# A change to a kernel

A Trainium2 kernel in raw Bass. Each change is traced through the code before it is run; then its result is given, and at the end why.

## The inputs

From the reference program:

~~~python
D_MODEL = 1024
BATCH = 1
SEQ = 512
DEPTH = 1
DEC_BATCH = 8
DEC_SEQ = 1
PAST_LEN = 4096
PAGE_SIZE = 128
D_RNN = D_MODEL
RG_BLOCKS = 16
RG_BW = D_RNN // RG_BLOCKS
CONV_W = 4
RG_C = 8.0
GLA_HEADS = 4
GLA_DK = D_MODEL // 2
GLA_DV = D_MODEL
GLA_DKH = GLA_DK // GLA_HEADS
GLA_DVH = GLA_DV // GLA_HEADS
GLA_RANK = 16
GLA_TAU = 16.0
GLA_CHUNK = 64
N_GROUPS = 4
EXP_PER_GROUP = 8
N_EXPERTS = N_GROUPS * EXP_PER_GROUP
D_EXPERT = 512
TOP_K = 2
MOE_BLOCK = 128
ALPHA = (2.0 * DEPTH) ** 0.25
BETA = (8.0 * DEPTH) ** -0.25
LN_EPS = 1e-5
RMS_EPS = 1e-6
N_IN = 2 * D_RNN + 2 * GLA_DK + 2 * GLA_DV + GLA_RANK + 2 * D_MODEL
kernel_name = 'hawk_gla_hiermoe_deepnorm_adaln_step'
F32 = jnp.float32
~~~

The reference program's inputs, by name, type and shape:

~~~text
x_prompt: float32 [1, 512, 1024]
x_sample: float32 [8, 1, 1024]
state_conv: float32 [1, 8, 3, 1024]
state_rglru: float32 [1, 8, 1024]
state_gla: float32 [1, 8, 4, 128, 256]
c_prompt: float32 [1, 1024]
c_sample: float32 [8, 1024]
w_mod: float32 [1, 1024, 6144]
b_mod: float32 [1, 6144]
w_in: float32 [1, 1024, 7184]
b_in: float32 [1, 7184]
conv_w: float32 [1, 4, 1024]
conv_b: float32 [1, 1024]
rg_wa: float32 [1, 16, 64, 64]
rg_ba: float32 [1, 1024]
rg_wx: float32 [1, 16, 64, 64]
rg_bx: float32 [1, 1024]
rg_lambda: float32 [1, 1024]
gla_wa2: float32 [1, 16, 512]
gla_ba: float32 [1, 512]
gla_norm_g: float32 [1, 256]
p_a: float32 [1, 1024, 1024]
p_b: float32 [1, 1024, 1024]
w_o: float32 [1, 1024, 1024]
ln1_g: float32 [1, 1024]
ln1_b: float32 [1, 1024]
w_grp: float32 [1, 1024, 4]
b_grp: float32 [1, 4]
w_exp: float32 [1, 1024, 32]
b_exp: float32 [1, 32]
we_gate: float32 [1, 32, 1024, 512]
we_up: float32 [1, 32, 1024, 512]
we_down: float32 [1, 32, 512, 1024]
ln2_g: float32 [1, 1024]
ln2_b: float32 [1, 1024]
~~~

## The kernel

This version passes the check below. Parts that the changes do not touch are left out, as marked.

~~~python
from contextlib import ExitStack
import concourse.bass as bass
from concourse import mybir
F32 = mybir.dt.float32
I32 = mybir.dt.int32
ACT = mybir.ActivationFunctionType
ALU = mybir.AluOpType
AX = mybir.AxisListType.X
P = 128
D = 1024
KD = D // P
T = 512
NS = 8
NT = T + NS
HALF = NT // 2
TILES = 5
ORDER = (4, 0, 1, 2, 3)
LAST_ORDER = (4, 0, 1, 2, 3)
CONV = 4
HEADS = 4
DKH = 128
DVH = 256
# ... lines 23 to 28 stand in the diff
NE = NG * EPG
DE = 512
CAP = 32
QT = P // CAP
QD = D // QT
SLOTS = 3
SLOT_KEYS = SLOTS + 1
PAIRS = 2 * NT
NBLK = 64
TW = NBLK + 4
RUN = 4
OOB = 1 << 18
UNITS = ((0, 3, 4), (1, 2, 6), (7, 8, 5))
ALPHA = 2.0 ** 0.25
LN_EPS = 1e-5
RMS_EPS = 1e-6
BIG = 1e30
MAX = 3.4e38
WT = KD * 512
BLOCKS = (("q", 0), ("k", 0), ("ga", 1), ("gb", 0), ("gb", 1), ("pa", 0), ("pa", 1), ("pb", 0), ("pb", 1))
MERGES = 2
PRODUCTS = 7
ONE, SIX, FIVE, TWO, SEVEN, THREE, FOUR = range(1, PRODUCTS + 1)
AFTER_PA = PRODUCTS * 7
AFTER_PB = PRODUCTS * 9
R_C = 0
R_CONVST = 9
R_H0 = 33
R_CONVW = 41
# ... lines 58 to 61 left out
R_BIN = 49
R_MISC = 56
ROWS = 57
EARLY_MOD = 4
LATE_MOD = {("rx", 1): 4, ("rx", 3): 5, ("ry", 1): 6, ("ry", 3): 7, ("rx", 5): 8, ("rx", 7): 9, ("ry", 5): 10, ("ry", 7): 11}
def plan_jobs():
# ... lines 68 to 77 left out
    jobs += [("al", 0)] + [("la", c) for c in range(HEADS)]
# ... lines 79 to 114 left out
def build(nc, t, outs):
    (y_prompt, y_sample, new_conv_p, new_rg_p, new_gla_p, new_conv_s, new_rg_s, new_gla_s) = outs
    hf_dram = nc.dram_tensor("hf_scratch", (NT, D), F32, kind="Internal").ap()
# ... lines 118 to 120 left out
    with ExitStack() as ctx:
        def sem(name):
            return ctx.enter_context(nc.semaphore(name))
        MEM = 53100
        mem = ctx.enter_context(nc.sbuf_tensor("mem", [P, MEM], F32))
        ps = ctx.enter_context(nc.psum_tensor("ps", [P, 8, 512], F32))
# ... lines 127 to 137 left out
        B = 3 * WT
        hT = area(B, KD, NT)
        O = area(B + 4160, KD, NT)
# ... lines 141 to 146 left out
        G = area(6 * WT, KD, NT)
        A0 = 6 * WT + 6144
        A = area(A0, KD, NT)
        Q = area(A0 + 4160, KD, NT)
# ... lines 151 to 153 left out
        Z = area(Z0, KD, NT)
        L = area(Z0, HEADS, NT)
        K2 = area(Z0 + 2080, HEADS, NT)
        EX = area(TB, HEADS, NT)
        rg = {n: [area(Z0 + (2 * i + j) * NT, NT) for j in range(2)]
              for i, n in enumerate(("xc", "r", "i", "a"))}
        rg["th"] = [area(TB + j * NT, NT) for j in range(2)]
        rg["sq"] = [area(TB + (2 + j) * NT, NT) for j in range(2)]
        o_tok = area(B + 4160, NCH, 2 * DVH)
        S = [area(Z0, HEADS, DVH), area(Z0 + 1040, HEADS, DVH)]
        kout_tok = area(Z0 + 2080, 4, 512)
        st = [area(TB + 1024 * j, HEADS, DVH) for j in range(2)]
        vb = area(TB + 2560, HEADS, DVH)
        attm = [area(TB + 2048 + 256 * j, HEADS, CH) for j in range(2)]
        bias_v = area(TB + 2560, D)
        squared = area(TB + 3584, DVH)
        GE = 6 * WT + KD * NT
        qz = area(GE, NS, HEADS * 32)
# ... lines 172 to 218 left out
        fp = keep(KD, ROWS)
        cs = keep(KD, 9)
        modT = keep(16, 9)
        alpha_w = keep(KD, RANK)
# ... lines 223 to 228 left out
        ela = keep(HEADS, NS)
        dec = keep(HEADS, NCH)
        bt = keep(HEADS, NCH)
# ... lines 232 to 238 left out
        wa2 = area(2 * WT + 2048, 512)
        al = area(2 * WT + 2560, NT)
        scan_mask = area(2 * WT + 3080, NT)
# ... lines 242 to 245 left out
        last_sum = keep(4, HALF)
        Z0_pairs = area(Z0, 4, 2 * NT)
        rhs_sum = [area(TB + 1040 * j, 4, HALF) for j in range(3)] + [last_sum]
        early_lhs = [v_samp.rearrange("p (k n) -> p k n", k=4), last_sum.rearrange("p k n -> p (k n)")[:, 0:1024]
                     .rearrange("p (k n) -> p k n", k=4)] + [Z0_pairs[:, :, 256 * j:256 * j + 256] for j in range(2)]
        early_rhs = [area(TB + 3584 + 1040 * j, 4, HALF) for j in range(2)] + [area(B + 4160 + 1040 * j, 4, HALF) for j in range(2)]
        assert TB + 3584 + 2080 <= 6 * WT + 2048
        u2 = keep(2, HALF)
        c22 = area(TB + 3120, 2, HALF)
        part = v_samp[:, 0:2 * HALF].rearrange("p (j n) -> p j n", j=2)
# ... lines 256 to 275 left out
        earlier = rtmp(4, NE)
# ... lines 277 to 282 left out
        row = rtmp(3)
        turns = rtmp(10)
        place_no = rtmp(CAP)
        at = rtmp(TILES, 2)
# ... lines 287 to 310 left out
        pack_in = sem("pack_in")
        rows_in = [sem(f"rows_in{i}") for i in range(TILES)]
        early_in = [sem(f"early_in{k}") for k in range(KD)]
        early_done = sem("early_done")
        bmod_in = sem("bmod_in")
        mod_w_in = sem("mod_w_in")
        mod_ready = sem("mod_ready")
        small_in = sem("small_in")
        bd_in = sem("bd_in")
        consts = sem("consts")
        pool_step = sem("pool_step")
        act_step = sem("act_step")
        dve_step = sem("dve_step")
        xn_ready = sem("xn_ready")
        rstd_q = sem("rstd_q")
        rstd_a = sem("rstd_a")
        cs_ready = sem("cs_ready")
        modT_ready = sem("modT_ready")
        hT_act = sem("hT_act")
        hT_dve = sem("hT_dve")
        lam_q = sem("lam_q")
        lam_a = sem("lam_a")
        lam_ready = sem("lam_ready")
        rx_ready = sem("rx_ready")
        ry_ready = sem("ry_ready")
        xc_ready = sem("xc_ready")
        gates_ready = sem("gates_ready")
        th_ready = sem("th_ready")
        sqrt_ready = sem("sqrt_ready")
        ya_ready = sem("ya_ready")
        al_ready = sem("al_ready")
        nabs_ready = sem("nabs_ready")
        log_ready = sem("log_ready")
        bcum_ready = sem("bcum_ready")
        e1_ready = sem("e1_ready")
        dexp_q = sem("dexp_q")
        e2_ready = sem("e2_ready")
        gla_in_ready = sem("gla_in_ready")
        bias_in = sem("bias_in")
        vs_ready = sem("vs_ready")
        v_ready = sem("v_ready")
        qz_clear = sem("qz_clear")
        qz_ready = sem("qz_ready")
        os_added = sem("os_added")
        kt_ready = sem("kt_ready")
        at_done = sem("at_done")
        attm_ready = sem("attm_ready")
        o_done = sem("o_done")
        o_copied = sem("o_copied")
        s_ready = sem("s_ready")
        st_in = [sem(f"st_in{j}") for j in range(2)]
        st_ready = sem("st_ready")
        vs_out = sem("vs_out")
        vb_in = sem("vb_in")
        st_out = [sem(f"st_out{j}") for j in range(2)]
        ssq_ready = sem("ssq_ready")
        var_ready = sem("var_ready")
        rms_ready = sem("rms_ready")
        rstd_ready = sem("rstd_ready")
        on_ready = sem("on_ready")
        mod_out = sem("mod_out")
        mod_back = sem("mod_back")
# ... lines 373 to 428 left out
        def slot_banks(job):
            s = 2 * (INDEX[job] % 3)
            return ps[:, s:s + 2, :]
        def two_halves(job):
            return slot_banks(job)[:, :, 0:HALF]
        def halves(v):
            return v.rearrange("p (h n) -> p h n", h=2)
# ... lines 436 to 442 left out
        def product_bank(s, b):
            at = 2 * PRODUCT_SLOT[s >= MERGES][b]
            return ps[:, at:at + 2, 0:HALF]
# ... lines 446 to 452 left out
        EARLY_T, LATE_T = slice(0, HALF), slice(HALF, NT)
# ... lines 454 to 456 left out
        def _(sp):
# ... lines 458 to 478 left out
            sp.dma_start(alpha_w[:], t["w_in"][0][:, 5120:5136].rearrange("(k p) n -> p k n", p=P)).then_inc(small_in, 16)
# ... lines 480 to 496 left out
            sp.dma_start(bias_v, t["b_in"][0:1, 3 * D:4 * D].to_broadcast([P, D])).then_inc(bias_in, 16)
# ... lines 498 to 539 left out
            def load_expert(slot, m, e):
                w = t[("we_gate", "we_up", "we_down")[m]][0, bass.ds(e, 1) if not isinstance(e, int) else slice(e, e + 1)]
# ... lines 542 to 612 left out
                sp.wait_ge(st_out[j], 16 * (NS // 2))
        @block.gpsimd
        def _(pool):
            steps = [0]
            def link(ins):
                steps[0] += 1
                ins.then_inc(pool_step, 1)
                pool.wait_ge(pool_step, steps[0])
            link(pool.memset(packrows[0:ROWS, :], 0.0))
            pool.sem_inc(rows_clear, 1)
            link(pool.memset(eps[:], LN_EPS))
            link(pool.memset(ident[:], 0.0))
            link(pool.memset(ones[:], 1.0))
            link(pool.memset(maskT[:], 1.0))
            link(pool.affine_select(out=ident[:], in_=ident[:], compare_op=ALU.not_equal, fill=1.0, base=0,
                               pattern=[[-1, P]], channel_multiplier=1))
            link(pool.affine_select(out=upper[:], in_=ones[:], compare_op=ALU.is_ge, fill=0.0, base=-1,
                               pattern=[[1, P]], channel_multiplier=-1))
            link(pool.affine_select(out=sel8[0:9, :], in_=ones[0:9, :], compare_op=ALU.is_ge, fill=0.0, base=-8,
                               pattern=[[0, P]], channel_multiplier=1))
            for q in range(2):
                m = maskT[64 * q:64 * q + 64, :]
                link(pool.affine_select(out=m, in_=m, compare_op=ALU.is_ge, fill=0.0, base=0,
                                   pattern=[[1, CH]], channel_multiplier=-1))
            pool.sem_inc(consts, 1)
            pool.wait_ge(early_done, 1)
            link(pool.memset(bd[0], 0.0))
            link(pool.memset(bd[1], 0.0))
            for g, name in enumerate(("rg_wa", "rg_wx")):
# ... lines 642 to 648 stand in the diff
            pool.sem_inc(consts, 1)
            pool.wait_ge(mod_out, 16)
            link(pool.memset(area(GE, 1128 + DVH), 0.0))
            pool.sem_inc(qz_clear, 1)
            pool.wait_ge(z_ready, 2)
            ii = iota_i.bitcast(I32)
            link(pool.iota(ii[:, 0:NG], pattern=[[1, NG]], base=-99, channel_multiplier=0))
            link(pool.tensor_copy(j4[:], ii[:, 0:NG]))
            link(pool.iota(ii[:, 0:NE], pattern=[[1, NE]], base=-99, channel_multiplier=0))
            link(pool.tensor_copy(j32[:], ii[:, 0:NE]))
            link(pool.iota(ii[:, 0:NBLK], pattern=[[1, NBLK]], base=0, channel_multiplier=0))
            link(pool.tensor_copy(blk_f[:], ii[:, 0:NBLK]))
            link(pool.iota(ii[:, 0:CAP].rearrange("p (a b) -> p a b", b=4), pattern=[[1, CAP // 4], [CAP // 4, 4]], base=0,
                           channel_multiplier=0))
            link(pool.tensor_copy(place_no[:], ii[:, 0:CAP]))
            link(pool.iota(ii[:, 0:3], pattern=[[-1, 3]], base=0, channel_multiplier=1))
            link(pool.tensor_copy(row[:], ii[:, 0:3]))
            link(pool.iota(ii[:, 0:10], pattern=[[SLOTS, 10]], base=SLOTS, channel_multiplier=0))
            link(pool.tensor_copy(turns[:], ii[:, 0:10]))
            for q in range(QT):
                link(pool.memset(q_base[CAP * q:CAP * q + CAP, :], float(QT * OOB + q)))
                link(pool.memset(q_no[CAP * q:CAP * q + CAP, :], float(q)))
            for k in range(2):
                link(pool.iota(ii[:, 0:TILES], pattern=[[2 * P, TILES]], base=k - OOB, channel_multiplier=2))
                link(pool.tensor_copy(names[:, :, k], ii[:, 0:TILES]))
            link(pool.memset(LG[:, 4, :], 0.0))
            pool.sem_inc(iotas, 1)
            for s in STARTS_AT_ONE:
                pool.sem_inc(s, 1)
# ... lines 678 to 686 left out
            def gather(j):
                pool.sem_inc(turned, 1)
                pool.indirect_dma_start(xg[j], None, hf_dram.rearrange("t (q d) -> (t q) d", q=QT),
                                        bass.IndirectOffsetOnAxis(ap=gidx[j][:, 0:1], axis=0),
                                        bounds_check=QT * NT - 1, oob_is_err=False).then_inc(xg_in[j], 16)
# ... lines 692 to 719 left out
                        pool.tensor_copy(gidx[j], column(i * 2 + (j + 2), 0)).then_inc(gidx_copied, 1)
                        pool.wait_ge(gidx_copied, i * 2 + (j + 3))
                        gather(j)
                    if j == 1:
                        with pool.If(n > i * 2):
                            scatter(i, 0)
                    elif not isinstance(i, int):
                        with pool.If(n > i * 2 - 1):
                            scatter(i - 1, 1)
            two_blocks(0)
            with pool.Fori(0, NBLK // 2 // RUN) as run:
                with pool.If(n > run * (2 * RUN) + 1):
                    with pool.Fori(0, RUN) as step:
                        two_blocks(run * RUN + step + 1)
        @block.scalar
        def _(sc):
            steps = [0]
            def link(ins):
                steps[0] += 1
                ins.then_inc(act_step, 1)
                sc.wait_ge(act_step, steps[0])
            b_in = t["b_in"]
            sc.wait_ge(rows_clear, 1)
            packs = [(R_C, 8, t["c_sample"]), (R_C + 8, 1, t["c_prompt"]),
                     (R_CONVST, 24, t["state_conv"][0].rearrange("b w d -> (b w) d")),
                     (R_H0, 8, t["state_rglru"][0]), (R_CONVW, CONV, t["conv_w"][0]), (R_CONVB, 1, t["conv_b"]),
                     (R_BA, 1, t["rg_ba"]), (R_BX, 1, t["rg_bx"]), (R_LAM, 1, t["rg_lambda"]),
                     (R_BIN, 5, b_in[:, 0:5120].rearrange("o (r d) -> (o r) d", d=D)),
# ... lines 748 to 754 stand in the diff
            def root_x(n, a, b):
                sc.wait_ge(rstd_q, n + 1)
                sc.activation(xmv[:, a:b, 2], xmv[:, a:b, 1], ACT.Sqrt).then_inc(rstd_a, 1)
            root_x(0, 0, 2)
            await_job(sc, ("pack", 0))
            link(sc.activation(fp[:], slot_banks(("pack", 0))[:, 0, :].rearrange("p (k r) -> p k r", r=64)[:, :, 0:ROWS],
                               ACT.Copy))
            sc.sem_inc(slot_free[0], 1)
            sc.activation(cs[:], fp[:, :, R_C:R_C + 9], ACT.Silu).then_inc(cs_ready, 1)
            def copy_mod(m):
                await_job(sc, ("mod", m))
                for g in range(4):
                    ins = sc.activation(mod_sb[0:9, m * 512 + g * P:m * 512 + (g + 1) * P],
                                        slot_banks(("mod", m))[32 * g:32 * g + 9, 0, 0:P], ACT.Copy)
                    if g < 3:
                        ins.then_inc(mod_ready, 1)
                    else:
                        link(ins)
                sc.sem_inc(mod_ready, 1)
                sc.sem_inc(freed(("mod", m)), 1)
            for i in range(TILES):
                if i == 0:
                    root_x(1, 2, 5)
                await_job(sc, ("xt", i))
                v = slot_banks(("xt", i)).rearrange("p h (k n) -> p (h k) n", k=4)[:, :, 0:rows(i)]
                sc.activation(hT[:, :, i * P:i * P + rows(i)], v, ACT.Copy).then_inc(freed(("xt", i)), 1)
            sc.wait_ge(early_done, 1)
            for g in range(2):
# ... lines 783 to 785 left out
            for k in range(0, KD, 2):
                sc.activation(hT[:, k, 0:T], hT[:, k, 0:T], ACT.Identity, bias=modT[:, k, 8:9],
# ... lines 788 to 790 left out
            sc.activation(lam[:, 3, :], lam[:, 2, :], ACT.Ln, bias=1.0).then_inc(lam_a, 1)
# ... lines 792 to 794 left out
            for g in range(2):
                for c in range(4 * g, 4 * g + 4):
                    await_job(sc, ("rx", c))
                    link(sc.activation(halves(A[:, c, :]), two_halves(("rx", c)), ACT.Identity,
                                       bias=fp[:, c, R_BIN:R_BIN + 1]))
# ... lines 800 to 805 left out
                for c in range(4 * g, 4 * g + 4):
                    await_job(sc, ("ry", c))
                    link(sc.activation(halves(O[:, c, :]), two_halves(("ry", c)), ACT.Gelu_apprx_tanh,
                                       bias=fp[:, c, R_BIN + 1:R_BIN + 2]))
                    sc.sem_inc(freed(("ry", c)), 1)
                    sc.sem_inc(ry_ready, 1)
                    if c > 4 * g:
                        sqrt_step(c - 1)
                    if c == 0:
                        sc.wait_ge(lam_ready, 1)
                    if c >= 2:
                        sc.wait_ge(ya_ready, c - 1)
                    for name, job, row in (("r", "ra", R_BA), ("i", "ri", R_BX)):
                        await_job(sc, (job, c))
                        link(sc.activation(halves(rg[name][c % 2]), two_halves((job, c)), ACT.Sigmoid,
                                           bias=fp[:, c, row:row + 1]))
                        sc.sem_inc(freed((job, c)), 1)
                    sc.activation(rg["a"][c % 2], rg["r"][c % 2], ACT.Exp, scale=lam[:, 5, c:c + 1]).then_inc(gates_ready, 1)
                    sc.activation(rg["th"][c % 2], rg["r"][c % 2], ACT.Tanh, scale=lam[:, 4, c:c + 1]).then_inc(gates_ready, 1)
                    if ("ry", c) in LATE_MOD:
                        copy_mod(LATE_MOD[("ry", c)])
            sqrt_step(7)
            for s in range(MERGES):
                dst, c0 = merged(s)
                sc.wait_ge(product_done, PRODUCTS * s + ONE)
                if s:
                    sc.wait_ge(c_taken, 2 * s)
                sc.activation(u2, product_bank(s, 0), ACT.Copy).then_inc(p1_copied, 1)
                sc.wait_ge(product_done, PRODUCTS * s + TWO)
                for j in range(2):
                    ins = sc.activation(dst[:, c0 + j, EARLY_T], product_bank(s, 0)[:, j, :], ACT.Identity,
# ... lines 837 to 846 stand in the diff
                sc.activation(halves(L[:, c, :]), two_halves(("la", c)), ACT.Identity,
                              bias=fp[:, c, R_MISC:R_MISC + 1]).then_inc(freed(("la", c)), 1)
            sc.wait_ge(nabs_ready, 1)
            link(sc.activation(EX[:], EX[:], ACT.Exp))
            sc.activation(EX[:], EX[:], ACT.Ln, bias=1.0).then_inc(log_ready, 1)
            sc.wait_ge(bcum_ready, 1)
            sc.activation(L[:], EX[:], ACT.Exp, scale=1.0 / TAU).then_inc(e1_ready, 1)
            sc.activation(K2[:], EX[:], ACT.Exp, scale=-1.0 / TAU).then_inc(e1_ready, 1)
            sc.wait_ge(dexp_q, 1)
            sc.activation(EX[:, :, 0:T], EX[:, :, 0:T], ACT.Exp, scale=1.0 / TAU).then_inc(e2_ready, 1)
            for i in range(4):
                await_job(sc, ("kt", i))
                ins = sc.activation(kout_tok[:, i, :], slot_banks(("kt", i))[:, 0, :], ACT.Copy)
                ins.then_inc(freed(("kt", i)), 1)
            sc.sem_inc(kt_ready, 1)
            def gate(c):
                await_job(sc, ("gg", c))
                sc.activation(halves(G[:, c, :]), two_halves(("gg", c)), ACT.Silu, bias=fp[:, c, R_BIN + 4:R_BIN + 5])\
                  .then_inc(freed(("gg", c)), 1)
            sc.wait_ge(mod_out, 16)
            for n in range(NCH):
                gate(n)
                sc.wait_ge(o_done, n + 1)
                for h in range(2):
                    link(sc.activation(squared, ps[:, 7, DVH * h:DVH * h + DVH], ACT.Square,
                                       accum_out=ssq[:, 2 * n + h:2 * n + h + 1]))
                sc.activation(o_tok[:, n, :], ps[:, 7, :], ACT.Copy).then_inc(o_copied, 1)
            sc.wait_ge(os_added, NCH)
# ... lines 875 to 884 left out
            def merge_gate(job, c):
                dst, row = (Z, 5) if job == "ga" else (Q, 6)
                await_job(sc, (job, c))
                link(sc.activation(halves(dst[:, c, :]), two_halves((job, c)), ACT.Sigmoid,
                                   bias=fp[:, c, R_BIN + row:R_BIN + row + 1]))
# ... lines 890 to 902 left out
            for s in range(MERGES, len(BLOCKS)):
# ... lines 904 to 908 left out
                dst, c0 = merged(s)
                row = R_BIN + (5 if BLOCKS[s][0] == "ga" else 6)
                bias = [fp[:, c, row:row + 1] for c in range(c0, c0 + 4)]
                sc.wait_ge(product_done, PRODUCTS * s + TWO)
                for j in range(2):
                    ins = sc.activation(dst[:, c0 + j, EARLY_T], product_bank(s, 0)[:, j, :], ACT.Sigmoid, bias=bias[j])
                ins.then_inc(c11_taken, 1)
                sc.wait_ge(c_taken, 2 * s + 1)
                for j in range(2):
                    sc.activation(dst[:, c0 + j, LATE_T], dst[:, c0 + j, LATE_T], ACT.Sigmoid, bias=bias[j])
                sc.wait_ge(c_taken, 2 * s + 2)
                for j in range(2, 4):
                    ins = sc.activation(dst[:, c0 + j, :], dst[:, c0 + j, :], ACT.Sigmoid, bias=bias[j])
# ... lines 922 to 924 left out
            for k, (job, m) in enumerate((("rlT", 11), ("hlT", 9))):
                await_job(sc, (job, 0))
                link(sc.activation(outrow[k][0:m, :].rearrange("p (h n) -> p h n", h=2), slot_banks((job, 0))[0:m], ACT.Copy))
# ... lines 928 to 930 left out
            for g in range(4):
                ins = sc.activation(lt[0:NS, g * 256:(g + 1) * 256], slot_banks(("wo", 4))[32 * g:32 * g + NS, 0, 0:256], ACT.Copy)
# ... lines 933 to 938 left out
            def root_rows(x, r, n):
                sc.wait_ge(rstd_q, n)
                link(sc.activation(ps[0:r, 6:8, :], x.rearrange("t (h n) -> t h n", h=2), ACT.Square, bias=mv[0:r, 1:2],
                                   accum_out=mv[0:r, 4:5]))
                sc.activation(mv[0:r, 2:3], mv[0:r, 4:5], ACT.Sqrt, bias=eps[0:r, :], scale=1.0 / D).then_inc(rstd_a, 1)
            for p, i in enumerate(ORDER):
# ... lines 945 to 949 left out
                v = slot_banks(("ht", i)).rearrange("p h (k n) -> p (h k) n", k=4)[:, :, 0:rows(i)]
# ... lines 951 to 968 left out
            def two_blocks(i):
                for j in range(2):
                    with sc.If(n > i * 2 + j):
# ... lines 972 to 983 left out
                        sc.activation(factor[j], g2q, ACT.Identity, bias=keep_now[j][:, 1:2], scale=keep_now[j][:, 0:1])\
# ... lines 985 to 997 left out
            for p, i in enumerate(LAST_ORDER):
                r = rows(i)
                sc.wait_ge(fin_q, p + 1)
                link(sc.activation(squares[0:r, :], ft[i][0:r, :], ACT.Square, bias=fmv[0:r, i, 1:2],
                                   accum_out=fmv[0:r, i, 4:5]))
                sc.activation(fmv[0:r, i, 2:3], fmv[0:r, i, 4:5], ACT.Sqrt, bias=eps[0:r, :], scale=1.0 / D).then_inc(fin_a, 1)
        @block.vector
        def _(v):
            steps = [0]
            def link(ins):
                steps[0] += 1
                ins.then_inc(dve_step, 1)
                v.wait_ge(dve_step, steps[0])
# ... lines 1011 to 1055 left out
            mt = slot_banks(("modT", 0))[:, 0, 0:144].rearrange("p (a b) -> p a b", b=9)
# ... lines 1057 to 1061 left out
            for k in range(1, KD, 2):
                v.tensor_scalar(hT[:, k, 0:T], hT[:, k, 0:T], modT[:, 8 + k, 8:9], modT[:, k, 8:9], ALU.mult, ALU.add)\
                 .then_inc(hT_dve, 1)
            hs = hT[:, :, T:NT]
            link(v.tensor_tensor(hs, hs, modT[:, 8:16, 0:8], ALU.mult))
            v.tensor_tensor(hs, hs, modT[:, 0:8, 0:8], ALU.add).then_inc(hT_dve, 1)
            lm = fp[:, :, R_LAM]
# ... lines 1069 to 1074 left out
            SOURCE = {"q": hT, "k": hT, "ga": hT, "gb": hT, "pa": A, "pb": G}
# ... lines 1076 to 1120 left out
            def early_tile(s):
                dst, c0 = merged(s)
                def place(cols, half, product):
                    for j in range(2):
                        c = cols.start + j
                        link(v.scalar_tensor_tensor(dst[:, c, half], product[:, j, :], fp[:, c, R_BIN + 2:R_BIN + 3], u2[:, j, :],
                                                    ALU.add, ALU.add))
                low, high = slice(c0, c0 + 2), slice(c0 + 2, c0 + 4)
# ... lines 1129 to 1147 left out
            def merge_tile(s):
                gate = BLOCKS[s][0] in ("ga", "gb")
                dst, c0 = merged(s)
                low, high = slice(c0, c0 + 2), slice(c0 + 2, c0 + 4)
# ... lines 1152 to 1163 left out
                if not gate:
                    v.wait_ge(sig_ready, c0 + (4 if BLOCKS[s][0] == "pa" else 12))
# ... lines 1166 to 1178 left out
                late = dst[:, low, LATE_T] if gate else part
                link(v.tensor_tensor(late, u2, product_bank(s, 2), ALU.add))
                v.sem_inc(c_taken, 1)
                if not gate:
                    weigh(low, LATE_T, part)
                    join(low, LATE_T)
                take_product(s, FOUR)
                early = dst[:, high, EARLY_T] if gate else part
                link(v.tensor_tensor(early, u2, product_bank(s, 3), ALU.add))
                v.sem_inc(c_taken, 1)
                if not gate:
                    weigh(high, EARLY_T, part)
# ... lines 1191 to 1193 left out
            def conv(c):
# ... lines 1195 to 1198 left out
                w = [fp[:, c, R_CONVW + k:R_CONVW + k + 1] for k in range(CONV)]
                link(v.tensor_copy(rl[:, c, :], A[:, c, 509:520]))
                link(v.tensor_scalar(xc[:], A[:, c, :], w[3], fp[:, c, R_CONVB:R_CONVB + 1], ALU.mult, ALU.add))
                for k in range(1, CONV):
                    link(v.scalar_tensor_tensor(xc[:, k:T], A[:, c, 0:T - k], w[3 - k], xc[:, k:T], ALU.mult, ALU.add))
                for k in range(3):
                    s = fp[:, c, R_CONVST + k:R_CONVST + 24:3]
                    link(v.scalar_tensor_tensor(xc[:, T:NT], s, w[k], xc[:, T:NT], ALU.mult, ALU.add))
                v.sem_inc(xc_ready, 1)
            def recur(c):
# ... lines 1209 to 1224 left out
                link(v.tensor_tensor(tmp8[:, 0, :], a[:, T:NT], fp[:, c, R_H0:R_H0 + 8], ALU.mult))
                link(v.tensor_tensor_scan(h[:, 0:T], a[:, 0:T], u[:, 0:T], 0.0, ALU.mult, ALU.add))
                link(v.tensor_tensor(h[:, T:NT], u[:, T:NT], tmp8[:, 0, :], ALU.add))
                link(v.tensor_copy(hl[:, c, :], h[:, T - 1:NT]))
# ... lines 1229 to 1240 left out
            v.wait_ge(freed(("la", 3)), INDEX[("la", 3)] // 3 + 1)
            v.wait_ge(freed(("la", 2)), INDEX[("la", 2)] // 3 + 1)
            v.wait_ge(freed(("la", 1)), INDEX[("la", 1)] // 3 + 1)
# ... lines 1244 to 1248 left out
            for h in range(HEADS):
# ... lines 1250 to 1253 left out
            link(v.tensor_copy(ela[:], L[:, :, T:NT]))
            link(v.tensor_copy(dec[:], L[:, :, CH - 1:T:CH]))
            for h in range(HEADS):
# ... lines 1257 to 1259 left out
            def take_v(j):
                await_job(v, ("v", j))
                g, i = 512 * (j // 2), 2 * (j % 2)
                link(v.tensor_tensor(v_tok[:, i:i + 2, g:g + 512], slot_banks(("v", j)),
# ... lines 1264 to 1266 left out
            def take_v_samples(g):
                await_job(v, ("vs", g))
                for a in range(4):
                    c = slice(512 * g + P * a, 512 * g + P * a + P)
                    link(v.tensor_tensor(v_samp[0:NS, c], slot_banks(("vs", g))[32 * a:32 * a + NS, 0, 0:P],
# ... lines 1272 to 1277 left out
            for h in range(HEADS):
                link(v.tensor_scalar_mul(area(GE + 32 * h, NS, HEADS * 32 + 1)[:, :, 0], Q[:, h, T:NT], DKH ** -0.5))
            v.sem_inc(qz_ready, 1)
            link(v.scalar_tensor_tensor(Q[:, 0:HEADS, 0:T], Q[:, 0:HEADS, 0:T], DKH ** -0.5, L[:, :, 0:T],
                                        ALU.mult, ALU.mult))
            v.wait_ge(e2_ready, 1)
            link(v.tensor_tensor(EX[:, :, 0:T], EX[:, :, 0:T], Q[:, HEADS:8, 0:T], ALU.mult))
            take_v(0)
            link(v.tensor_tensor(Q[:, HEADS:8, 0:T], Q[:, HEADS:8, 0:T], K2[:, :, 0:T], ALU.mult))
# ... lines 1287 to 1291 left out
            def add_samples(n):
                await_job(v, ("os", n))
                link(v.tensor_tensor(o_samp, o_samp, slot_banks(("os", n))[:, 0, 0:DVH], ALU.add))
                v.sem_inc(freed(("os", n)), 1)
                v.sem_inc(os_added, 1)
            for n in range(NCH):
# ... lines 1298 to 1304 left out
                link(v.tensor_scalar(am, ps[q:q + 64, 6, 0:256].rearrange("p (h i) -> p h i", h=HEADS), MAX, -MAX,
                                     ALU.min, ALU.max))
                link(v.tensor_tensor(am, am, maskT[q:q + 64, :].unsqueeze(1).to_broadcast([64, HEADS, CH]), ALU.mult))
# ... lines 1308 to 1313 left out
                ds = slot_banks(("ds", n)).rearrange("p b (h w) -> p (b h) w", w=DVH)
                new = S[(n + 1) % 2]
                for h in range(HEADS):
# ... lines 1317 to 1324 left out
                for h in range(HEADS):
                    link(v.tensor_scalar_mul(st[n % 2][:, h, :], st[n % 2][:, h, :], ela[:, h, n:n + 1]))
                v.wait_ge(vb_in, 16 * (n + 1))
                for h in range(HEADS):
                    link(v.scalar_tensor_tensor(st[n % 2][:, h, :], vb[:, h, :], Q[:, HEADS + h, T + n:T + n + 1],
# ... lines 1330 to 1338 left out
            def gate_outputs(m):
                await_job(v, ("ot", m))
                for d in range(2):
                    if m < 4:
                        o = slot_banks(("ot", m))[:, d, :].rearrange("p (h i) -> p h i", h=HEADS)
                        g = G[:, d:KD:2, P * m:P * m + P]
                    else:
                        o = slot_banks(("ot", m))[:, d, 0:P].rearrange("p (h i) -> p h i", h=HEADS)[:, :, 0:NS]
                        g = G[:, d:KD:2, T:NT]
                    link(v.scalar_tensor_tensor(g, o, fp[:, 4 + d, R_MISC:R_MISC + 1], g, ALU.mult, ALU.mult))
# ... lines 1349 to 1370 left out
            def add_route_bias(i):
# ... lines 1372 to 1375 left out
                link(v.tensor_tensor(LG[0:r, i, :], slot_banks(("lg", i))[0:r, 0, 0:NG + NE], route_b[0:r, :], ALU.add))
                v.sem_inc(freed(("lg", i)), 1)
            v.wait_ge(lnp_in, 32)
            for p, i in enumerate(ORDER):
# ... lines 1380 to 1386 left out
                else:
                    await_job(v, ("wo", i))
                    link(v.tensor_tensor(uh, slot_banks(("wo", i))[0:r], modvec(0, i).rearrange("p (h n) -> p h n", h=2),
# ... lines 1390 to 1456 left out
            rk = slot_banks(("rk", 0))[:, 0, 0:TILES * NE].rearrange("p (t e) -> p t e", e=NE)
            link(v.tensor_scalar_add(cnt_i[:], slot_banks(("rk", 0))[:, 1, 0:NE], float(CAP - 1)))
# ... lines 1459 to 1493 left out
            link(v.tensor_scalar(idx[:, 0:NBLK, 1], slot_banks(("table", 0))[:, 0, 0:NBLK], float(QT), q_base[:, 0:1],
# ... lines 1495 to 1504 left out
            link(v.tensor_copy(plan[0:1, 0:3 * NBLK], slot_banks(("plan", 0))[0:1, 0, 0:3 * NBLK]))
# ... lines 1506 to 1567 left out
                if p:
                    settle(p - 1)
            settle(TILES - 1)
        @block.tensor
        def _(pe):
            def start(job):
                n = INDEX[job]
                if n >= 3:
                    pe.wait_ge(slot_free[n % 3], n // 3)
                return slot_banks(job)
            def done(ins):
                ins.then_inc(job_done, 1)
            tiles = [0]
            def weight_tile():
                s, _, turn = RING[tiles[0]]
                tiles[0] += 1
                pe.wait_ge(w_in_slot[s], 16 * turn)
                return ring[s]
            def tile_used():
                pe.sem_inc(w_used, 1)
            def project_half(out, h, w, col, m, src, row_ready=None):
                for k in range(KD):
                    if row_ready is not None:
                        row_ready(k)
                    ins = pe.matmul(out[0:m, h, 0:HALF], w[:, k, col:col + m], src[:, k, h * HALF:(h + 1) * HALF],
                                    start=(k == 0), stop=(k == KD - 1))
                return ins
            def project(job, w, col, m, src):
                out = start(job)
# ... lines 1597 to 1603 stand in the diff
                ins = pe.transpose(out[:, 0, k * 64:k * 64 + ROWS], packrows[0:ROWS, k * P:(k + 1) * P], ident[0:ROWS, 0:ROWS])
            done(ins)
            def transpose_x(i):
                out = start(("xt", i))
                pe.wait_ge(xn_ready, i + 1)
                r = rows(i)
                for k in range(KD):
                    ins = pe.transpose(out[:, k // 4, (k % 4) * P:(k % 4) * P + r], xn[i % 2][0:r, k * P:(k + 1) * P],
                                       ident[0:r, 0:r])
                done(ins)
            def modulation(m, w):
                out = start(("mod", m))
                for k in range(KD + 1):
                    for g in range(4):
                        o = out[32 * g:32 * g + 9, 0, 0:P]
                        if k < KD:
                            pe.matmul(o, cs[:, k, :], w[:, k, g * P:(g + 1) * P], start=(k == 0), stop=False)
                        else:
                            ins = pe.matmul(o, ones[0:1, 0:9], mod_sb[0:1, m * 512 + g * P:m * 512 + (g + 1) * P],
                                            start=False, stop=True)
                done(ins)
            def late_modulation(job):
                if job in LATE_MOD:
                    m = LATE_MOD[job]
                    pe.wait_ge(mod_w_in, 16 * (m - EARLY_MOD + 1))
                    modulation(m, mod_w)
            def early_modulation(k):
                pe.wait_ge(early_in[k], 16)
                for g in range(4):
# ... lines 1633 to 1643 left out
            for k in range(2, KD + 2):
                if k < TILES:
                    transpose_x(k)
                early_modulation(k - 2)
            pe.wait_ge(mod_ready, 4)
            out = start(("modT", 0))
            for c in range(16):
                ins = pe.transpose(out[:, 0, c * 9:c * 9 + 9], mod_sb[0:9, c * P:(c + 1) * P], ident[0:9, 0:9])
            done(ins)
            def hT_row(k):
                pe.wait_ge(hT_dve if k % 2 else hT_act, k // 2 + 1)
            def last_of_tile(job):
                pe.wait_ge(job_done, INDEX[job] + 1)
                tile_used()
            for g in range(2):
                w = weight_tile()
                for c in range(4 * g, 4 * g + 4):
                    if c == 0:
                        out = start(("rx", 0))
                        project_half(out, 0, w, 0, P, hT, hT_row)
                        pe.wait_ge(hT_dve, 1 + KD // 2)
                        done(project_half(out, 1, w, 0, P, hT))
                    else:
                        project(("rx", c), w, (c % 4) * P, P, hT)
                    late_modulation(("rx", c))
                last_of_tile(("rx", 4 * g + 3))
                w = weight_tile()
                for c in range(4 * g, 4 * g + 4):
                    project(("ry", c), w, (c % 4) * P, P, hT)
# ... lines 1673 to 1679 stand in the diff
                        for h in range(2):
                            ins = pe.matmul(out[:, h, 0:HALF], gate[:, c, :], rg["xc"][c % 2][:, h * HALF:(h + 1) * HALF],
                                            start=True, stop=True)
                        done(ins)
                    late_modulation(("ry", c))
            def product(s, b, lhs, rhs, opens):
                for j in range(2):
                    for k in range(4):
                        ins = pe.matmul(product_bank(s, b)[:, j, :], lhs[:, k, j * P:(j + 1) * P], rhs[:, k, :],
                                        start=(opens and k == 0), stop=(k == 3), skip_group_check=not opens)
                ins.then_inc(product_done, 1)
            def jobs_in_slot(s, job):
                return sum(1 for n in range(INDEX[job]) if n % 3 == s)
            def block_products(s):
                x = {"q": hT, "k": hT, "ga": hT, "gb": hT, "pa": A, "pb": G}[BLOCKS[s][0]]
                lhs, rhs = sums_of(s)
                first = {0: ("al", 0), MERGES: ("rlT", 0)}.get(s)
                slots = PRODUCT_SLOT[s >= MERGES]
                w = weight_tile()
                if BLOCKS[s] == ("pa", 0):
                    pe.wait_ge(ya_ready, KD)
                if BLOCKS[s] == ("pb", 0):
                    pe.wait_ge(yb_ready, 2 * TILES)
                if first:
                    pe.wait_ge(slot_free[slots[0]], jobs_in_slot(slots[0], first))
                else:
                    pe.wait_ge(c11_taken, s)
                product(s, 0, w[:, 0:4, 0:256], x[:, 0:4, EARLY_T], True)
                if first:
                    pe.wait_ge(slot_free[slots[1]], jobs_in_slot(slots[1], first))
                pe.wait_ge(sums_ready, 2 * s + 1)
                product(s, 1, lhs[1], rhs[1], True)
                if first:
                    pe.wait_ge(slot_free[slots[2]], jobs_in_slot(slots[2], first))
                else:
                    pe.wait_ge(c_taken, 2 * s - 1)
                product(s, 2, lhs[0], rhs[0], True)
                pe.wait_ge(p1_copied, s + 1)
                product(s, 0, w[:, 4:8, 0:256], x[:, 4:8, EARLY_T], False)
                if s == MERGES:
                    pe.wait_ge(o_copied, NCH)
                if s:
                    pe.wait_ge(c_taken, 2 * s)
                pe.wait_ge(sums_ready, 2 * s + 2)
                product(s, 3, lhs[2], rhs[2], True)
                pe.wait_ge(p_taken, 2 * s + 1)
                product(s, 2, lhs[3], x[:, 4:8, LATE_T], False)
                pe.wait_ge(p_taken, 2 * s + 2)
                product(s, 3, w[:, 4:8, 256:512], rhs[3], False)
                pe.wait_ge(product_done, PRODUCTS * (s + 1))
                tile_used()
            for s in range(MERGES):
                block_products(s)
# ... lines 1733 to 1744 stand in the diff
                w = weight_tile()
                out = start(("vs", g))
                for k in range(KD):
                    for a in range(4):
                        ins = pe.matmul(out[32 * a:32 * a + NS, 0, 0:P], hT[:, k, T:NT], w[:, k, a * P:(a + 1) * P],
                                        start=(k == 0), stop=(k == KD - 1))
                done(ins)
                for j in range(2 * g, 2 * g + 2):
                    out = start(("v", j))
                    for i in range(2):
                        at = (2 * (j % 2) + i) * P
                        for k in range(KD):
                            ins = pe.matmul(out[:, i, :], hT[:, k, at:at + P], w[:, k, :],
                                            start=(k == 0), stop=(k == KD - 1))
                    done(ins)
                last_of_tile(("v", 2 * g + 1))
            pe.wait_ge(gla_in_ready, 1)
            for i in range(4):
                out = start(("kt", i))
                for h in range(HEADS):
                    ins = pe.transpose(out[:, 0, h * P:(h + 1) * P], EX[:, h, i * P:(i + 1) * P], ident[:])
                done(ins)
            pe.wait_ge(v_ready, 4)
            pe.wait_ge(kt_ready, 1)
            pe.wait_ge(c_taken, 2 * MERGES)
            for n in range(NCH):
                q, tile = 64 * (n % 2), n // 2
                cols = slice(n * CH, (n + 1) * CH)
                if n >= 1:
                    pe.wait_ge(attm_ready, n)
                for h in range(HEADS):
                    ins = pe.matmul(ps[q:q + 64, 6, h * CH:(h + 1) * CH], Q[:, HEADS + h, cols], Q[:, h, cols],
# ... lines 1777 to 1779 left out
                for h in range(HEADS):
# ... lines 1781 to 1783 left out
                done(ins)
# ... lines 1785 to 1787 left out
                project_half(gate, 0, w, (n % 4) * P, P, hT)
# ... lines 1789 to 1803 left out
                done(project_half(gate, 1, w, (n % 4) * P, P, hT))
# ... lines 1805 to 1810 left out
                for h in range(HEADS):
                    ins = pe.matmul(out[32 * h:32 * h + 32, 0, 0:DVH], qz[:, n, 32 * h:32 * h + 32], st[n % 2][:, h, :],
                                    start=True, stop=True)
                done(ins)
            def turn_outputs(m):
                pe.wait_ge(on_ready, min(8 * m + 8, 8 * 4) // 2 + (1 if m == 4 else 0))
                out = start(("ot", m))
                for d in range(2):
# ... lines 1819 to 1821 left out
                    to = out[:, d, :].rearrange("p (h n i) -> p h n i", h=HEADS, n=2)
# ... lines 1823 to 1826 left out
                done(ins)
            w = weight_tile()
            for c in range(4):
                project(("ga", c), w, c * P, P, hT)
# ... lines 1831 to 1838 left out
            for job, src, m in (("rlT", rl, 11), ("hlT", hl, 9)):
                out = start((job, 0))
                for k in range(KD):
                    ins = pe.transpose(out[0:m, k // 4, (k % 4) * P:(k % 4 + 1) * P], src[:, k, :], ident[:])
                done(ins)
            def turn_hf(p):
# ... lines 1845 to 1851 left out
                done(ins)
            def logits(p):
# ... lines 1854 to 1860 left out
                done(ins)
# ... lines 1862 to 1864 left out
            for p, i in enumerate(ORDER):
                r = rows(i)
                out = start(("wo", i))
                if i == 4:
                    for k in range(KD):
                        if k == 4:
                            pe.wait_ge(z_ready, 2)
                        for g in range(4):
                            ins = pe.matmul(out[32 * g:32 * g + NS, 0, 0:256], Z[:, k, T:NT],
# ... lines 1874 to 1881 left out
                done(ins)
                if p >= 1:
                    turn_hf(p - 1)
            def idle_turns(job, count):
                for _ in range(count):
                    pe.matmul(slot_banks(job)[:, 1, 0:P], ident[:], ident[:], start=True, stop=True)
            def turn_until(job, first, last, count):
                for step in beats[first:last]:
# ... lines 1890 to 1909 left out
            done(ins)
# ... lines 1911 to 1918 left out
            done(ins)
# ... lines 1920 to 1924 left out
            done(ins)
# ... lines 1926 to 2022 left out
_INS = ["x_prompt", "x_sample", "state_conv", "state_rglru", "state_gla", "c_prompt", "c_sample", "w_mod", "b_mod",
        "w_in", "b_in", "conv_w", "conv_b", "rg_wa", "rg_ba", "rg_wx", "rg_bx", "rg_lambda", "gla_wa2", "gla_ba",
        "gla_norm_g", "p_a", "p_b", "w_o", "ln1_g", "ln1_b", "w_grp", "b_grp", "w_exp", "b_exp", "we_gate", "we_up",
        "we_down", "ln2_g", "ln2_b"]
_OUTS = [(1, T, D), (NS, 1, D), (1, 1, CONV - 1, D), (1, 1, D), (1, 1, HEADS, DKH, DVH), (1, NS, CONV - 1, D),
         (1, NS, D), (1, NS, HEADS, DKH, DVH)]
# ... lines 2029 to 2042 left out
~~~

## The check

Each version is built for the chip and then run in the instruction-level simulator with its race detector on. The run must end, and the outputs must be finite and agree with the reference within bounds. A version can fail by a data race, a semaphore race, a deadlock, NaN or inf, wrong values, a read of memory that it has not written, or a refusal by the build. The simulator fills memory that was never written with NaN and refuses most reads of bytes that still belong to an earlier tile.

## Change 1, to the kernel above

~~~diff
--- before.py
+++ after.py
@@ -23,6 +23,7 @@
 CH = 64
 NCH = T // CH
 RANK = 16
+PART = NT // 4
 TAU = 16.0
 NG = 4
 EPG = 8
@@ -642,7 +643,8 @@
                 w = t[name][0].rearrange("(c two) i j -> two i c j", two=2)
                 for q in range(2):
                     pool.dma_start(bd[g][64 * q:64 * q + 64, :, 64 * q:64 * q + 64], w[q]).then_inc(bd_in, 16)
-            pool.dma_start(wa2[0:RANK, :], t["gla_wa2"][0]).then_inc(bd_in, 16)
+            for q in range(4):
+                pool.dma_start(wa2[32 * q:32 * q + RANK, :], t["gla_wa2"][0]).then_inc(bd_in, 16)
             link(pool.memset(scan_mask[:], 1.0))
             link(pool.memset(scan_mask[:, 0:T:CH], 0.0))
             link(pool.memset(scan_mask[:, T:NT], 0.0))
@@ -748,7 +750,8 @@
                      (R_BIN + 5, 2, b_in[:, 5136:7184].rearrange("o (r d) -> (o r) d", d=D))]
             for r, m, src in packs:
                 sc.dma_start(packrows[r:r + m, :], src).then_inc(pack_in, 16)
-            for c0, m, src in ((0, 512, t["gla_ba"]), (512, 256, t["gla_norm_g"]), (768, RANK, b_in[:, 5120:5136])):
+            for c0, m, src in [(0, 512, t["gla_ba"]), (512, 256, t["gla_norm_g"])] + [
+                    (768 + 32 * q, RANK, b_in[:, 5120:5136]) for q in range(4)]:
                 sc.dma_start(packrows[R_MISC:R_MISC + 1, c0:c0 + m], src).then_inc(pack_in, 16)
             sc.dma_start(mod_sb[0:1, :], t["b_mod"][0:1, :]).then_inc(bmod_in, 16)
             sc.preload_act_table(ACT.Sqrt)
@@ -837,10 +840,12 @@
                                         bias=fp[:, c0 + j, R_BIN + 2:R_BIN + 3])
                 ins.then_inc(c11_taken, 1)
             await_job(sc, ("al", 0))
-            link(sc.activation(halves(al[0:RANK, :]), two_halves(("al", 0))[0:RANK], ACT.Identity,
-                               bias=fp[0:RANK, 6, R_MISC:R_MISC + 1]))
+            for q in range(4):
+                part = slice(32 * q, 32 * q + RANK)
+                link(sc.activation(al[part, 0:PART], slot_banks(("al", 0))[part, 0, 0:PART], ACT.Identity,
+                                   bias=fp[part, 6, R_MISC:R_MISC + 1]))
+                sc.sem_inc(al_ready, 1)
             sc.sem_inc(freed(("al", 0)), 1)
-            sc.sem_inc(al_ready, 1)
             sc.wait_ge(ya_ready, KD)
             for c in range(HEADS):
                 await_job(sc, ("la", c))
@@ -1597,7 +1602,7 @@
                 for h in range(2):
                     ins = project_half(out, h, w, col, m, src)
                 done(ins)
-            pe.wait_ge(pack_in, 16 * 14)
+            pe.wait_ge(pack_in, 16 * 17)
             pe.wait_ge(consts, 1)
             out = start(("pack", 0))
             for k in range(KD):
@@ -1673,7 +1678,7 @@
                     if c == 4 * g + 3:
                         last_of_tile(("ry", c))
                     if c == 0:
-                        pe.wait_ge(bd_in, 16 * 5)
+                        pe.wait_ge(bd_in, 16 * 8)
                     pe.wait_ge(xc_ready, c + 1)
                     for job, gate in (("ra", bd[0]), ("ri", bd[1])):
                         out = start((job, c))
@@ -1733,12 +1738,18 @@
             pe.wait_ge(c11_taken, MERGES)
             pe.wait_ge(c_taken, 2 * MERGES - 1)
             pe.wait_ge(small_in, 16 * 5)
-            project(("al", 0), alpha_w, 0, RANK, hT)
-            pe.wait_ge(al_ready, 1)
+            out = start(("al", 0))
+            for k in range(KD):
+                for q in range(4):
+                    ins = pe.matmul(out[32 * q:32 * q + RANK, 0, 0:PART], alpha_w[:, k, :], hT[:, k, PART * q:PART * q + PART],
+                                    start=(k == 0), stop=(k == KD - 1))
+            done(ins)
+            pe.wait_ge(al_ready, 4)
             for c in range(HEADS):
                 out = start(("la", c))
-                for h in range(2):
-                    ins = pe.matmul(out[:, h, 0:HALF], wa2[0:RANK, c * P:(c + 1) * P], al[0:RANK, h * HALF:(h + 1) * HALF],
+                for q in range(4):
+                    part, at_col = slice(32 * q, 32 * q + RANK), PART * (q % 2)
+                    ins = pe.matmul(out[:, q // 2, at_col:at_col + PART], wa2[part, c * P:(c + 1) * P], al[part, 0:PART],
                                     start=True, stop=True)
                 done(ins)
             for g in range(2):
~~~

### Trace

1. The hunks in order.
 a. `PART = NT // 4`: 520 // 4 = 130.
 b. Pool: `wa2` is loaded four times, at partitions 0, 32, 64 and 96, on `bd_in`.
 c. Scalar: the alpha bias is packed four times into row `R_MISC`, columns 768 + 32q, on `pack_in`.
 d. Scalar: four activations move `("al", 0)` into `al[part, 0:130]`, with four increments of `al_ready`.
 e. Tensor: the `pack_in` wait goes from 14 to 17 transfers.
 f. Tensor: the `bd_in` wait goes from 5 to 8 transfers.
 g. Tensor: `al` is built by four column tiles in bank half 0. `la` is built by four matmuls whose operands start at partitions 32q, two in each bank.

2. Hunk a: does 130 tile the tokens exactly? 4 × 130 = 520 = `NT`, and 2 × 130 = 260 = `HALF`. The slices of `hT` are 0:130, 130:260, 260:390 and 390:520. This closes.

3. Hunk b: are the new bytes inside the buffer? `wa2 = area(2 * WT + 2048, 512)` is a column range, and `wa2[part, c * P:(c + 1) * P]` with q = 3 reaches partition 111. `al` starts at 2·WT + 2560, just after it, so there is no overlap in columns. The loads come after `pool.wait_ge(early_done, 1)`, as the single load did. The lines that define `area` are left out, but every caller uses it as a column range over the partitions.

4. Hunks b and f: transfers on `bd_in` are 2 × 2 = 4 for the blocks and now 4 for `wa2`, so 8. The wait `pe.wait_ge(bd_in, 16 * 8)` is for the full total, so no mixture of partial completions can meet it early. It sits on the tensor queue before the first `("ra", 0)`, well before `la`. Closed by that line.

5. Hunks c and e: `packs` has 11 entries: `R_C`, `R_C + 8`, `R_CONVST`, `R_H0`, `R_CONVW`, `R_CONVB`, `R_BA`, `R_BX`, `R_LAM`, `R_BIN` and `R_BIN + 5`. The small list had 3, so 14, and now has 2 + 4 = 6, so 17. `pe.wait_ge(pack_in, 16 * 17)` agrees. Destination columns are 768:784, 800:816, 832:848 and 864:880, which do not overlap `gla_norm_g` at 512:768. The row is cleared first, by `sc.wait_ge(rows_clear, 1)`.

6. Does the bias reach the right partitions? Column 768 + 32q is k = 6, p = 32q after the transpose by 128s. `fp[part, 6, R_MISC:R_MISC + 1]` reads partitions 32q to 32q + 15 at k = 6. All four copies land where they are read.

7. Hunk g, `al`: each trip writes `out[32 * q:32 * q + RANK, 0, 0:PART]`, 16 rows by 130 columns, q = 0..3, with K = 128. Does `start=(k == 0)` of q = 1 clear the group of q = 0? The Trainium skill on PSUM says the cleared region is the bank times the quadrants written, and groups in different quadrants of one bank are independent. Each q has its own quadrant. Different column tiles may also write one bank at the same time on disjoint partitions. For k = 0, 3 and 7 the operand widths are 16 stationary columns and 130 moving columns, both legal. `done(ins)` on the last matmul is enough because matmuls complete in program order.

8. Hunk d: q = 0 reads PSUM partitions 0:16, columns 0:130; q = 3 reads 96:112. Exactly these were written, so no unwritten byte is read. Each `link` waits for completion before `sc.sem_inc(al_ready, 1)`, so `al_ready` = 4 means all four parts are in SBUF. `freed(("al", 0))` still rises once, after the reads. The tensor queue needs no `al` increment beyond these, so there is no cycle.

9. The name `part` is also an outer tile, `part = v_samp[...]`. Does the new assignment hide it where it is needed? The printed uses of the tile are in the vector function, which has its own scope. The scalar and tensor functions assign it locally, and no printed line of either reads the tile. Some scalar lines are left out and cannot be settled.

10. Hunk g, `la`, values: `wa2[part, ...]` is [16, 128] at partition 32q, and `al[part, 0:PART]` is [16, 130] at the same partitions. The product covers tokens 130q to 130q + 129. The output is bank q // 2, column 130·(q % 2): q = 0 to bank 0 at 0, q = 1 to bank 0 at 130, q = 2 to bank 1 at 0, q = 3 to bank 1 at 130. `two_halves` reads 0:260 of both banks, which is the right token order. Each `start=True` clears only bits, and nothing accumulates later, so finished data survive.

11. `la`, concurrency: can q = 0 and q = 1 write one bank at the same time? Both outputs are `out[:, 0, ...]`, all 128 partitions, so the same bank and the same four quadrants. Their operands start at partitions 0 and 32 with K = 16, so the row groups differ. The Trainium skill on the TensorEngine says that row-tiled matmuls in different row groups run concurrently, with starts about 4 ns apart. Completion in program order does not keep their writes apart.

12. The rule for that case: the Trainium skill on PSUM states that different row tiles cannot access the same bank at once, that software must keep them apart, and that a collision was measured at four or more fp32 columns per matmul. Here each writes 130 columns. Between q = 0 and q = 1 there is no wait; the only statement in the loop is the slice assignment. The pair q = 2 and q = 3 does the same in bank 1. Pair q = 1 and q = 2 is in different banks, which is harmless. All four trips c = 0..3 repeat the pattern.

13. Could the column tiles of step 7 be the same fault? No: there the row group is the whole array and the partitions are disjoint. The old `la` loop used partitions 0:16 for both matmuls, hence one row group, and one bank per half. The new hazard comes only from the row tiles sharing a bank.

14. Weighing: counts, token indices, bias placement, bits and hand-overs all close. What stays open is the pair of row tiles in one PSUM bank, present in the first `la` trip with nothing between them. The forecast is a PSUM bank conflict at `("la", 0)`. The doubt is whether the detector treats two writes of one engine to disjoint columns as a conflict; if not, the values are right and the version passes.

Verdict before the run: it fails with a data race (chance of passing: 36 in 100).

### Result

The version failed with a data race.

~~~text
PsumBankConflict: PSUM bank conflict (core 0): PE WRITE(ps) and the earlier PE WRITE(ps) both use PSUM bank 0, partitions 0-31, and nothing orders them: the earlier instruction is PE instruction #821 and engine PE is only synchronized with PE instructions through #820. PSUM collision: two Tensor Engine matmuls from different row tiles (stationary operands at SBUF partitions 0 and 32, tiling mode 32x128) write the same PSUM bank quadrant (partitions 0-127 and 0-127) without ordering. The PE array runs different row tiles of one tiling mode concurrently; on trn2 this is NRT error 1004 (PSUM_COLLISION) at 4 or more fp32 columns per matmul and silently wrong sums at 1-2 columns.
Prior Instruction I-4329 :  PE Matmult wait:S[slot_free0]>=16 out=[dt.float32@ps_set:[[4096, 128], [1, 130]]] in=[dt.float32@mem_set+10752:[[53100, 16], [1, 130]], dt.float32@mem_set+10240:[[53100, 16], [1, 128]]] start_tensor_calc=True stop_tensor_calc=True tile_size=(32, 128) tile_position=(0, 0) 
Current Instruction I-4330 :  PE Matmult out=[dt.float32@ps_set+130:[[4096, 128], [1, 130]]] in=[dt.float32@mem_set+1709952:[[53100, 16], [1, 130]], dt.float32@mem_set+1709440:[[53100, 16], [1, 128]]] start_tensor_calc=True stop_tensor_calc=True tile_size=(32, 128) tile_position=(32, 0) 
~~~

## Why change 1 failed

Another version passed the same check. Against the failing version:

~~~diff
--- before.py
+++ after.py
@@ -340,6 +340,7 @@
         sqrt_ready = sem("sqrt_ready")
         ya_ready = sem("ya_ready")
         al_ready = sem("al_ready")
+        la_half = sem("la_half")
         nabs_ready = sem("nabs_ready")
         log_ready = sem("log_ready")
         bcum_ready = sem("bcum_ready")
@@ -1745,13 +1746,21 @@
                                     start=(k == 0), stop=(k == KD - 1))
             done(ins)
             pe.wait_ge(al_ready, 4)
-            for c in range(HEADS):
-                out = start(("la", c))
-                for q in range(4):
-                    part, at_col = slice(32 * q, 32 * q + RANK), PART * (q % 2)
-                    ins = pe.matmul(out[:, q // 2, at_col:at_col + PART], wa2[part, c * P:(c + 1) * P], al[part, 0:PART],
+            def decay_parts(c, first):
+                out = slot_banks(("la", c))
+                for h in range(2):
+                    q = 2 * h + first
+                    part, at_col = slice(32 * q, 32 * q + RANK), PART * first
+                    ins = pe.matmul(out[:, h, at_col:at_col + PART], wa2[part, c * P:(c + 1) * P], al[part, 0:PART],
                                     start=True, stop=True)
-                done(ins)
+                return ins
+            for heads in ((0, 1, 2), (3,)):
+                for c in heads:
+                    start(("la", c))
+                    decay_parts(c, 0).then_inc(la_half, 1)
+                for c in heads:
+                    pe.wait_ge(la_half, c + 1)
+                    done(decay_parts(c, 1))
             for g in range(2):
                 w = weight_tile()
                 out = start(("vs", g))
~~~

The fault is in the new `la` loop. For each `c`, `q` = 0 and `q` = 1 both write `out[:, 0, ...]`, all 128 partitions of one bank, from operands at partitions 0 and 32. The message shows this pair: I-4329 at `tile_position=(0, 0)`, columns from 0, and I-4330 at `tile_position=(32, 0)`, columns from 130, both 130 wide in `ps`, bank 0. I-4329 carries the `slot_free0` wait; I-4330 has none, so PE is synchronised only through #820 and not with #821.

The rule stands in the Trainium skill on PSUM and again in the message: different row tiles must not write one bank at the same time, and software must order them. Disjoint columns do not help.

The repair's second hunk issues only the first part of each half, so the two matmuls of a call write banks `h` = 0 and 1, each with its own row tile. The second parts follow `pe.wait_ge(la_half, c + 1)`. The increment sits on the `h` = 1 matmul, the later one; matmuls complete in program order, so it covers the `h` = 0 write too. The first hunk only declares the semaphore. This cures the fault.

A chip would raise an error here too: the skill page measured error 1004 at four or more fp32 columns, and each write here has 130.

The trace in hindsight. Steps 11 and 12 decided it: the pair `q` = 0 and `q` = 1, one bank, row groups at partitions 0 and 32, no wait. The message names exactly that pair. Recounted: 4 × 130 = 520; 8 transfers on `bd_in`; 11 + 6 = 17 on `pack_in`; both agree with the waits. The result settles the doubt in step 14: the detector does treat two unordered PE writes from different row tiles of one tiling mode to disjoint columns of one PSUM bank and quadrant as a conflict. The pass of the repaired version, which keeps the rest of the change, bears out steps 7 and 8 on the `al` tiles in the simulator. Step 3 rested on the left-out definition of `area`, and step 9 on left-out scalar lines.

To carry over. When a matmul is split over operands at different 32-partition starts, check that no two row tiles of one tiling mode write the same PSUM bank and quadrant without a wait or an explicit drain between them, even at disjoint columns.
